# A change to a kernel

A Trainium2 kernel in raw Bass. Each change is traced through the code before it is run; then its result is given, and at the end why.

## The inputs

From the reference program:

~~~python
D_MODEL = 1024
BATCH = 1
SEQ = 256
DEPTH = 2
N_A = DEPTH // 2
N_B = DEPTH - N_A
Q_BLOCK = 128
RMS_EPS = 1e-6
FOX_HEADS = 16
FOX_HEAD_DIM = D_MODEL // FOX_HEADS
FOX_WIDTH = FOX_HEADS * FOX_HEAD_DIM
MLA_HEADS = 16
MLA_NOPE = 64
MLA_ROPE = 32
MLA_V = 64
KV_RANK = 4 * MLA_V
Q_RANK = 12 * MLA_V
ROPE_THETA = 10000.0
D_FF = ((8 * D_MODEL // 3 + 255) // 256) * 256
DEPTH_2 = 1
CHUNK = 64
N_MEM = 256
EPS = 1e-6
SB_HEADS = 8
SB_HEAD_DIM = 64
SB_WIDTH = SB_HEADS * SB_HEAD_DIM
SB_Q_BLOCK = 128
GDN_HEADS = 4
GDN_HEAD_DIM = 128
GDN_WIDTH = GDN_HEADS * GDN_HEAD_DIM
CONV_WIDTH = 4
X_HEADS = 4
X_HEAD_DIM = D_MODEL // X_HEADS
PEER_HEADS = 8
PEER_KEYS = 128
PEER_EXPERTS = PEER_KEYS * PEER_KEYS
PEER_TOPK = 16
PEER_QDIM = 256
PEER_TOKEN_BLOCK = 128
IN_SPLIT_SIZES = (SB_WIDTH, SB_WIDTH, SB_WIDTH, GDN_WIDTH, GDN_WIDTH, GDN_WIDTH, GDN_WIDTH,
                  GDN_HEADS, GDN_HEADS, D_MODEL, D_MODEL)
_drawn_inputs = setup_inputs
def setup_inputs(seed=0):
    out = dict(first_inputs(seed))
    for name, value in second_inputs(seed + 1).items():
        if name != "x":
            out[name + "_2"] = value
    return out
def setup_inputs(seed=0):
    import zlib
    import numpy as np
    out = dict(_drawn_inputs(seed))
    spreads = {}
    factors = {'kv_norm': 4.293,
     'ckv_norm': 3.917,
     'cq_norm': 5.163,
     'gdn_norm_g_2': 4.373,
     'g_cross_2': 6.994,
     'g_mem_2': 6.084,
     'g_final_2': 8.03,
     'g_peer_2': 8.0}
    for name, (base, spread) in spreads.items():
        noise = np.random.default_rng([zlib.crc32(name.encode()), seed]).standard_normal(out[name].shape)
        drawn = base * np.exp(spread * noise) if base else spread * noise
        out[name] = __import__('jax').numpy.asarray(drawn.astype(out[name].dtype))
    for name, factor in factors.items():
        out[name] = (out[name] * factor).astype(out[name].dtype)
    return out
~~~

## The kernel

This version passes the check below. Parts that the changes do not touch are left out, as marked.

~~~python
from contextlib import ExitStack, contextmanager
import numpy as np
import concourse.bass as bass
from concourse import mybir
F32, F32R, U32, I32 = mybir.dt.float32, mybir.dt.float32r, mybir.dt.uint32, mybir.dt.int32
ALU, ACT = mybir.AluOpType, mybir.ActivationFunctionType
AX = mybir.AxisListType.X
ds = bass.ds
P = 128
NT = 2
S = NT * P
D = 1024
# ... lines 13 to 18 left out
PAIRS = 8
KVR, QR, ROPE, NOPE = 256, 768, 32, 64
# ... lines 21 to 70 left out
class Tally:
# ... lines 72 to 74 left out
    def add(self, sem, n=1):
        if self.i is None:
            self.base[sem] = self.base.get(sem, 0) + n
        else:
            self.local[sem] = self.local.get(sem, 0) + n
# ... lines 80 to 83 left out
    def next(self, sem, n=1):
        self.add(sem, n)
        return self.due(sem)
    @contextmanager
    def loop(self, label, n):
        key = f"{self.name}:{label}"
        self.per = self.per_iter.get(key, {})
        with self.eng.Fori(0, n) as i:
            self.i = i
            yield i
        found = {s.name: k for s, k in self.local.items()}
        self.per_iter[key] = found
        for s, k in self.local.items():
            self.base[s] = self.base.get(s, 0) + n * k
        self.local, self.i, self.per = {}, None, {}
def program(nc, a, out, per_iter):
    with ExitStack() as ctx:
        def sb(name, shape, dt=F32):
            return ctx.enter_context(nc.sbuf_tensor(name, shape, dt))
        sems = {}
        def sem(name):
            if name not in sems:
                sems[name] = ctx.enter_context(nc.semaphore(name))
            return sems[name]
# ... lines 108 to 110 left out
        def twin(name, shape):
            at = -(-nc.sbuf_base // 32) * 32
# ... lines 113 to 115 left out
        ps = ctx.enter_context(nc.psum_tensor("ps", [P, 8, 512], F32))
        CT = sb("CT", [P, NCONST])
        SLOT, SLOTR = zip(*(twin(f"SLOT{s}", [P, 4096]) for s in range(4)))
        H = sb("H", [P, NT, D])
        XS = sb("XS", [P, NT, D])
        XT, XTR = twin("XT", [P, KC, S])
# ... lines 122 to 125 left out
        GCOL = sb("GCOL", [P, P])
# ... lines 127 to 131 left out
        def const(name, rows=P):
# ... lines 133 to 149 left out
        KT = arena(512, 2, S)
# ... lines 151 to 177 left out
        PRE = arena(0, 12, S + CONV - 1)
# ... lines 179 to 196 left out
        MEM_PARTS = (XT2R, XTR)
# ... lines 198 to 203 left out
        def upper(s, at, twin_=False):
            return view((SLOTR if twin_ else SLOT)[s][:, at:at + KC * S], KC, S)
        OT_W = OTR[:]
        CK_AT = [(2, D), (0, 2 * D), (0, 2 * D), (3, D)]
# ... lines 208 to 221 left out
        PAIR = [SLOT[j // 2][:, (j % 2) * 2 * D:(j % 2 + 1) * 2 * D] for j in range(4)]
# ... lines 223 to 225 left out
        PAIR += [SLOT[2 + j // 2][:, (j % 2) * 2 * D:(j % 2 + 1) * 2 * D] for j in range(4)] + [OT[:].rearrange("p a b -> p (a b)")]
# ... lines 227 to 234 left out
        ASCR = sb("ASCR", [P, 64])
        POSI = sb("POSI", [P, S], I32)
        full = {r: [sem(f"full_{r}{b}") for b in range(8)] for r in "va"}
        free = {r: [sem(f"free_{r}{b}") for b in range(8)] for r in "va"}
        here = [sem(f"slot_here{s}") for s in range(4)]
        used = [sem(f"slot_used{s}") for s in range(4)]
# ... lines 241 to 245 left out
        def inner(x, n):
            shape = list(x.shape)
            names = "abc"[:len(shape) - 1]
            lhs = " ".join(names[:-1]) + f" ({names[-1]} o)"
            return x.rearrange(f"p {lhs} -> p {' '.join(names)} o", o=1).to_broadcast(shape + [n])
        def outer(x, n):
            return x.rearrange("p (o m) -> p o m", o=1).to_broadcast([x.shape[0], n, x.shape[1]])
# ... lines 253 to 266 left out
        g_at = dict(attn0=0, attn1=8, ffn0=16, ffn1=24, kv=32, ckv=40, cq=42, mix=48, cross=56, mem=64, peer=72, conv=80)
        def gcol(name, k, n):
            o = g_at[name] + k
            return GCOL[:, o:o + n]
        def rows(w, c0, c1):
            return w[:, c0:c1].rearrange("(k p) n -> p k n", p=P)
        x_in, mem_in = a["x"][0].rearrange("(t p) d -> p t d", p=P), a["mem_2"][0].rearrange("(t p) d -> p t d", p=P)
        fw = a["fox_w_in"][0]
        w_in = a["w_in_2"][0]
        w_uk = a["w_uk"].rearrange("(k p) h d -> p k (h d)", p=P)
# ... lines 277 to 289 stand in the diff
            T = Tally(sp, "sp", per_iter)
            def fill(s, *pairs, arrival=here):
                sp.wait_ge(used[s], T.due(used[s]))
                for dst, src in pairs:
                    sp.dma_start(dst, src).then_inc(arrival[s], 16)
                T.add(used[s])
            def slot(s, *shape):
                return view(SLOT[s][:, 0:int(np.prod(shape))], *shape)
            def row_gain(src):
                sp.wait_ge(sem("rowg_used"), T.due(sem("rowg_used")))
                sp.dma_start(ROWG[:], src.to_broadcast([P, D])).then_inc(sem("rowg_here"), 16)
                T.add(sem("rowg_used"))
            def qk(q_src, k_src):
                fill(0, (slot(0, q_src.shape[1], q_src.shape[2]), q_src))
                fill(1, (slot(1, k_src.shape[1], k_src.shape[2]), k_src))
            def kq(q_src, k_src):
                fill(1, (slot(1, k_src.shape[1], k_src.shape[2]), k_src))
                fill(0, (slot(0, q_src.shape[1], q_src.shape[2]), q_src))
            def dyn(w, off, n=P):
                return w[:, ds(off, n)].rearrange("(k p) n -> p k n", p=P)
            def two_tiles(w, c0=0, arrival=here):
                for c in range(2):
                    fill(2 + c, (slot(2 + c, KC, 512), rows(w, c0 + 512 * c, c0 + 512 * c + 512)), arrival=arrival)
            def ffn(l, after={}):
                wg, wu, wd = a["w_gate"][l], a["w_up"][l], a["w_down"][l]
                def blocks(at):
                    for b in range(2):
                        w = slot(b, 2, KC, P)
                        fill(b, (w[:, 0], dyn(wg, at + b * P)), (w[:, 1], dyn(wu, at + b * P)), arrival=raw_here)
                    for b in range(2):
                        fill(2 + b, (SLOT[2 + b][:, 0:D], wd[ds(at + b * P, P), :]), arrival=raw_here)
                ahead = max(after) + 1
                for n_ in range(ahead):
                    blocks(n_ * 256)
                    if n_ in after:
                        after[n_]()
                with T.loop(f"ffn{l}", FB // 2 - ahead) as i:
                    blocks((i + ahead) * 256)
            wckv, wcq = a["w_ckv_2"][0], a["w_cq_2"][0]
            def memory_weights(g):
                s, at = CK_AT[g]
                sp.dma_start(upper(s, at), rows(wckv, S * g, S * g + S)).then_inc(sem("memory_weights"), 16)
            def keep_keys(gs):
                sp.wait_ge(sem("keys_copied"), T.next(sem("keys_copied"), len(gs)))
                for g in gs:
                    sp.dma_start(a["kept_keys"][:, 512 * g:512 * g + 512], CK_KEYS[g]).then_inc(sem("kept"), 16)
                T.add(sem("kept"), 16 * len(gs))
            def keep_memory():
                sp.wait_ge(sem("memory_step"), 2)
                for h in range(2):
                    sp.dma_start(a["kept_memory"][h], MEM_PARTS[h][:].bitcast(F32)).then_inc(sem("kept"), 16)
                T.add(sem("kept"), 32)
# ... lines 342 to 347 stand in the diff
                ks = slice(2 * q, 2 * q + 2)
                sp.dma_start(slot(2, KC, 512)[:, ks, :], rows(fw, 2048, 2560)[:, ks, :]).then_inc(raw_here[q], 16)
                if q == 0:
                    sp.dma_start(WF[:], rows(fw, 3072, 3088)).then_inc(sem("wf_here"), 16)
            sp.dma_start(CT[:, P:], a["consts"][:, P:]).then_inc(sem("const_here"), 16)
            sp.dma_start(BF[:], a["fox_b_f"].to_broadcast([P, 16])).then_inc(sem("const_here"), 16)
            fill(3, (slot(3, KC, 512), rows(fw, 2560, 3072)))
            def pair(i):
                w = slot(i % 2, 2, KC, P)
                fill(i % 2, (w[:, 0], rows(fw, i * P, i * P + P)), (w[:, 1], rows(fw, D + i * P, D + i * P + P)))
# ... lines 358 to 360 left out
            sp.wait_ge(sem("pads_ready"), 1)
            sp.dma_start(KT[64:80, 0, :], CUMT).then_inc(sem("negcum_here"), 16)
            sp.dma_start(KT[0:16, 1, :], CUMT).then_inc(sem("negcum_here"), 16)
            wo = a["fox_w_o"][0]
            for i in range(2, PAIRS):
                pair(i)
                if i == 3:
                    sp.dma_start(MEM, mem_in).then_inc(sem("mem_here"), 16)
                if i < 6:
                    s, ks = 2 + (i - 2) // 2, slice(i % 2 * 4, i % 2 * 4 + 4)
                    if i % 2 == 0:
                        sp.wait_ge(used[s], T.due(used[s]))
                        T.add(used[s])
                    sp.dma_start(slot(s, KC, 512)[:, ks, :], rows(wo, 512 * (s - 2), 512 * (s - 1))[:, ks, :]).then_inc(here[s], 16)
            ffn(0, {1: lambda: memory_weights(0), 4: keep_memory})
            T.add(used[2])
            fill(0, (slot(0, KC, 288), rows(a["w_kv_a"], 0, 288)))
            sp.dma_start(POSI[:], a["positions"].to_broadcast([P, S])).then_inc(sem("pos_here"), 16)
            fill(1, (slot(1, 4, QR), w_dq[:, 0:4, :]))
            fill(3, (WPAD, rows(a["w_krope"], 0, P)), (slot(3, 2, D), w_uv))
            fill(2, (slot(2, 4, QR), w_dq[:, 4:8, :]))
            keep_keys([0])
            def queries(s, src):
                fill(s, (slot(s, QR // P, 2 * P), src), arrival=raw_here)
            def keys(src):
                fill(1, (slot(1, 2, P), src))
            queries(0, rows(w_uq, 0, 2 * P))
# ... lines 388 to 407 stand in the diff
            qk(rows(w_in, 0, P), rows(w_in, SBW, SBW + P))
            keep_keys([2, 3])
            T.add(used[3])
            with T.loop("sb", 3) as i:
                qk(dyn(w_in, i * P + P), dyn(w_in, i * P + (SBW + P)))
            sp.wait_ge(sem("kept"), T.due(sem("kept")))
            for n_, s_ in enumerate((3, 2, 3)):
                fill(s_, (slot(s_, KC, 512), rows(w_in, 1536 + 512 * n_, 2048 + 512 * n_)))
            fill(2, (slot(2, KC, 512), rows(w_in, 3072, 3584)))
            sp.wait_ge(used[0], T.due(used[0]))
            fill(0, (slot(0, KC, 8), rows(w_in, 3584, 3592)))
            for k_, name in enumerate(("gdn_a_log_2", "gdn_dt_bias_2")):
                sp.dma_start(GSM[:, 4 * k_:4 * k_ + 4], a[name].to_broadcast([P, 4])).then_inc(sem("gsm_here"), 16)
            sp.dma_start(GDNG, a["gdn_norm_g_2"].rearrange("o d -> d o")).then_inc(sem("gsm_here"), 16)
            for n_, s_ in enumerate((3, 2, 3, 2)):
                fill(s_, (slot(s_, KC, 512), rows(w_in, 3592 + 512 * n_, 4104 + 512 * n_)))
            fill(0, (slot(0, 4, D), a["w_sb_up_2"][0].rearrange("(k p) n -> p k n", p=P)))
            fill(1, (slot(1, 4, D), a["w_gdn_up_2"][0].rearrange("(k p) n -> p k n", p=P)))
            sp.wait_ge(sem("state_ready"), 1)
            for h in range(2):
                sp.dma_start(XMHL[h].bitcast(F32), a["kept_memory"][h]).then_inc(sem("mem_here"), 16)
            two_tiles(a["w_mix_out_2"][0])
            sp.dma_start(KALL, view(a["kept_keys"], KC, S)).then_inc(sem("mem_here"), 16)
            for s_ in range(2):
                fill(s_, (slot(s_, KC, 512), rows(wckv, D + 512 * s_, D + 512 * s_ + 512)), arrival=raw_here)
            two_tiles(wcq, arrival=raw_here)
            two_tiles(a["w_co_2"][0])
            row_gain(a["g_peer_2"])
            def head_weights(h):
                fill(0, (XT2[:].rearrange("p a b -> p (a b)"), a["w_pq_by_head"][ds(h, 1)].rearrange("o p c -> p (o c)")))
                fill(1, (SUBK[:], a["subkeys_turned"][:, ds(h * 2, 2), :]))
            sp.wait_ge(used[1], T.due(used[1]))
            head_weights(0)
            with T.loop("route", PH - 1) as i:
# ... lines 442 to 452 left out
        def _(pe):
# ... lines 454 to 458 left out
            def take(*banks):
                for b in banks:
                    pe.wait_ge(free["v"][b], T.due(free["v"][b]))
                    pe.wait_ge(free["a"][b], T.due(free["a"][b]))
            evacuated = take
            def release(s):
                pending.append(used[s])
# ... lines 466 to 476 left out
            def tr(outp, src):
                return pe.transpose(outp, src, IDENT)
# ... lines 479 to 505 left out
            def row_tile(s, banks, X, n=512, reader="v"):
                pe.wait_ge(here[s], T.next(here[s], 16))
# ... lines 508 to 555 left out
            def qk_part(s_):
                if s_ == 0:
                    take(0)
                pe.wait_ge(here[s_], T.next(here[s_], 16))
# ... lines 560 to 602 left out
            def grown_group(outp, parts):
                for k, pairs in enumerate(parts):
                    if k % 2 == 0:
                        evacuated(k // 2)
                    for n_, (l, r) in enumerate(pairs):
                        m = pe.matmul(outp, l, r, start=(k == 0 and n_ == 0), stop=(k == len(parts) - 1 and n_ == len(pairs) - 1))
                return m
            def memory_turned():
                pe.wait_ge(sem("memory_step"), T.next(sem("memory_step")))
                for g in range(KC // 2):
                    b = 4 + g
                    take(b)
                    for n_ in range(4):
                        k = 2 * g + n_ // 2
                        m = tr(ps[:, b, n_ * P:(n_ + 1) * P], MEM[:, n_ % 2, k * P:(k + 1) * P])
# ... lines 618 to 621 left out
            def memory_keys(g, b):
                pe.wait_ge(sem("memory_step"), g + 3)
                s, at = CK_AT[g]
                w = (CK_HIGH[g], upper(s, at, True))
                take(b)
                for c in range(2):
                    m = group(ps[:, b, c * S:(c + 1) * S],
                              sum((thirds(lambda h: w[h][:, k, c * P:(c + 1) * P], lambda h: MEM_PARTS[h][:, k, :]) for k in range(KC)), []))
                m.then_inc(full["a"][b], 1)
                T.add(free["a"][b])
            def ffn(l):
                turned(XS, KC, reader="a")
                flush()
                assert not pending
                def blocks(start=False, stop=False):
                    for b in range(2):
                        pe.wait_ge(sem(f"gu_split{b}"), T.next(sem(f"gu_split{b}")))
                        take(4 + b)
                        for g in range(2):
                            parts = [thirds(lambda h: WGU[:, b, h, g, k, :], lambda h: XH[:, h, k, :]) for k in range(KC)]
                            m = (grown_group if start else group)(ps[:, 4 + b, g * S:(g + 1) * S], parts if start else sum(parts, []))
                        m.then_inc(full["a"][4 + b], 1)
                        T.add(free["v"][4 + b])
                    for b in range(2):
                        pe.wait_ge(sem(f"dn_split{b}"), T.next(sem(f"dn_split{b}")))
                        evacuated(4 + b)
                        for t in range(NT):
                            for c in range(2):
                                o_ = 2 * t + c
                                for n_, (l_, r_) in enumerate(thirds(lambda h: HT[:, b, h, t * P:(t + 1) * P],
                                                                     lambda h: WDN[:, b, h, c * 512:(c + 1) * 512])):
                                    m = pe.matmul(ps[:, o_, :], l_, r_, start=(start and b == 0 and n_ == 0), stop=(stop and b == 1 and n_ == 2))
                                if stop and b == 1:
                                    m.then_inc(full["v"][o_], 1)
                                    T.add(free["v"][o_])
                        if not (stop and b == 1):
                            m.then_inc(sem(f"dn_used{b}"), 1)
                blocks(start=True)
                with T.loop(f"ffn{l}", FB // 2 - 2) as i:
                    blocks()
                blocks(stop=True)
                pending.append(sem("dn_used1"))
            pe.wait_ge(sem("ident_here"), T.next(sem("ident_here"), 16))
# ... lines 665 to 674 stand in the diff
            take(4)
            grown_group(ps[0:16, 4, 0:S], [thirds(lambda h: (WFH, WFL)[h][:, k, :], lambda h: XHL[h][:, k, :]) for k in range(KC)]).then_inc(full["v"][4], 1)
            T.add(free["v"][4])
            def logits_back():
                evacuated(4)
# ... lines 680 to 696 left out
            for t in range(NT):
                m = tr(ps[0:16, 5, t * P:(t + 1) * P], CQ[:, t, :])
# ... lines 699 to 709 left out
            def fox_turn():
                evacuated(5)
                take(7)
                for t in range(NT):
                    m = tr(ps[:, 7, t * P:(t + 1) * P], ON[:, t, :])
# ... lines 715 to 723 left out
            def fox_scores():
                evacuated(0, 6)
                for hh in range(2):
                    take(1 + hh)
                    first(pe.matmul(ps[:, 1 + hh, 0:P], QT[:, hh, 0:P], KT[:, hh, 0:P], start=True, stop=True))
                    pe.matmul(ps[:, 1 + hh, P:3 * P], QT[:, hh, P:S], KT[:, hh, :], start=True, stop=True).then_inc(full["v"][1 + hh], 1)
# ... lines 730 to 732 left out
            for i in range(PAIRS - 1):
# ... lines 734 to 768 left out
            pe.wait_ge(here[3], T.next(here[3], 32))
# ... lines 770 to 776 left out
            pe.wait_ge(here[0], T.next(here[0], 16))
# ... lines 778 to 782 left out
            pe.wait_ge(here[1], T.next(here[1], 16))
            pe.wait_ge(here[2], T.next(here[2], 16))
# ... lines 785 to 809 left out
            def mla_proj(grown=False, s=0):
                pe.wait_ge(here[1], T.next(here[1], 16))
# ... lines 812 to 824 left out
            def mla_scores(i):
                evacuated(0, 6)
                for hh in range(2):
                    take(1 + hh)
                    first(pe.matmul(ps[:, 1 + hh, 0:P], QT[:, hh, 0:P], KT[:, hh, 0:P], start=True, stop=True))
                    pe.matmul(ps[:, 1 + hh, P:3 * P], QT[:, hh, P:S], KT[:, hh, :], start=True, stop=True).then_inc(full["v"][1 + hh], 1)
# ... lines 831 to 846 left out
            pe.wait_ge(here[2], T.next(here[2], 16))
# ... lines 848 to 859 left out
            pe.wait_ge(sem("mem_here"), 48)
# ... lines 861 to 867 left out
            pe.wait_ge(here[2], T.next(here[2], 16))
# ... lines 869 to 873 left out
            def sb_scores(i):
                evacuated(0)
                for hh in range(2):
# ... lines 877 to 879 left out
                    pe.matmul(ps[:, 1 + hh, S:3 * P], KT[r, 0, P:S], QT[r, 0, P:S], start=True, stop=True).then_inc(full["v"][1 + hh], 1)
# ... lines 881 to 931 left out
            pe.wait_ge(here[3], T.next(here[3], 16))
# ... lines 933 to 939 left out
            for n_, s_ in ((1, 2), (2, 3)):
                pe.wait_ge(here[s_], T.next(here[s_], 16))
# ... lines 942 to 944 left out
            pe.wait_ge(here[0], T.next(here[0], 16))
# ... lines 946 to 952 left out
            def gate_part(n_, b, ks=range(KC)):
                c, t = n_ // 2, n_ % 2
                s_ = 3 - c % 2
                if ks[0] == 0:
                    if t == 0:
                        pe.wait_ge(here[s_], T.next(here[s_], 16))
# ... lines 959 to 1037 left out
            def up_part(n_, ks):
                c, t = n_ // 2, n_ % 2
                if n_ == 0 and ks[0] == 0:
                    pe.wait_ge(here[0], T.next(here[0], 16))
# ... lines 1042 to 1139 left out
            pe.wait_ge(here[1], T.next(here[1], 16))
# ... lines 1141 to 1146 left out
            for s_ in (2, 3):
                pe.wait_ge(here[s_], T.next(here[s_], 16))
# ... lines 1149 to 1158 left out
            pe.wait_ge(sem("mem_here"), 96)
# ... lines 1160 to 1181 left out
            pe.wait_ge(here[2], T.next(here[2], 16))
# ... lines 1183 to 1187 left out
            pe.wait_ge(here[3], T.next(here[3], 16))
# ... lines 1189 to 1201 left out
            def tile_query(t, banks):
                own = slice(t * P, (t + 1) * P)
                if t == 0:
                    pe.wait_ge(here[0], T.next(here[0], 16))
# ... lines 1206 to 1212 left out
            def tile_match(t, b_):
                own = slice(t * P, (t + 1) * P)
                if t == 0:
                    pe.wait_ge(here[1], T.next(here[1], 16))
# ... lines 1217 to 1242 left out
            def query(q):
                if q == 0:
                    pe.wait_ge(here[0], T.next(here[0], 16))
# ... lines 1246 to 1248 left out
            def match():
                release(0)
                pe.wait_ge(here[1], T.next(here[1], 16))
# ... lines 1252 to 1297 left out
        def _(act):
# ... lines 1299 to 1301 left out
            def signal(name):
                spare.append(len(spare) % 64)
                act.copy(ASCR[:, spare[-1]:spare[-1] + 1], CT[:, 0:1]).then_inc(sem(name) if isinstance(name, str) else name, 1)
            def root(n=NT):
                act.wait_ge(sem("rms_ready"), T.next(sem("rms_ready")))
                act.activation(RS[:, 0:n], RS[:, 0:n], ACT.Sqrt).then_inc(sem("rstd_ready"), 1)
# ... lines 1308 to 1323 left out
            def ot_copy(i, b=2):
                act.wait_ge(full["a"][b], T.next(full["a"][b]))
                act.copy(OT[:, ds(i, 1), :].rearrange("p o s -> p (o s)"), ps[:, b, 0:S]).then_inc(free["a"][b], 1)
            def qk_copy(scale):
                act.wait_ge(full["a"][0], T.next(full["a"][0]))
                act.mul(QT[:, 0, :], ps[:, 0, 0:S], scale)
                act.copy(KT[:, 0, :], ps[:, 0, S:2 * S]).then_inc(free["a"][0], 1)
            def high_gu(b):
                act.wait_ge(raw_here[b], T.next(raw_here[b], 32))
                act.copy(WGU[:, b, 0].rearrange("p g k n -> p (g k n)"), SLOT[b][:, 0:2 * KC * P]).then_inc(sem("high_ready"), 1)
            def high_dn(b):
                act.wait_ge(raw_here[2 + b], T.next(raw_here[2 + b], 16))
                act.wait_ge(sem(f"dn_used{b}"), T.due(sem(f"dn_used{b}")))
                act.copy(WDN[:, b, 0, :], SLOT[2 + b][:, 0:D]).then_inc(sem("high_ready"), 1)
# ... lines 1338 to 1347 left out
            def memory_columns(g):
                b = 4 + g
                act.wait_ge(full["a"][b], T.next(full["a"][b]))
                for k in (2 * g, 2 * g + 1):
                    m = act.activation(XT[:, k, :], ps[:, b, k % 2 * S:k % 2 * S + S], ACT.Copy, scale=gcol("mem", k, 1))
                m.then_inc(free["a"][b], 1)
            def copy_keys(g, b):
                act.wait_ge(full["a"][b], T.next(full["a"][b]))
                act.copy(CK_KEYS[g], ps[:, b, :]).then_inc(free["a"][b], 1)
                signal("keys_copied")
            def ffn(l):
                for b in range(2):
                    high_gu(b)
                if l == 0:
                    memory_columns(0)
                root()
                if l == 1:
                    copy_keys(1, 5)
                high_norm(XH[:, 0], f"ffn{l}")
                if l == 0:
                    for g in range(1, 4):
                        memory_columns(g)
                    signal("memory_scalar")
                for b in range(2):
                    high_dn(b)
                with T.loop(f"ffn{l}", FB // 2 - 1) as i:
                    for b in range(2):
                        gated(b)
                        high_gu(b)
                    for b in range(2):
                        high_dn(b)
                for b in range(2):
                    gated(b)
                act.activation(ASCR[:, 0:1], CT[:, 0:1], ACT.Sqrt)
                for t in range(NT):
                    for c in range(2):
                        act.wait_ge(sem("grown"), T.next(sem("grown")))
# ... lines 1385 to 1393 stand in the diff
            act.activation(XS[:, 1, :], H[:, 1, :], ACT.Square, accum_out=SS[:, 1:2]).then_inc(sem("squared"), 1)
            root()
            act.wait_ge(sem("ident_here"), T.next(sem("ident_here"), 16))
            for credit in (free["a"][3], free["a"][5], free["a"][2], *ring_used):
# ... lines 1398 to 1403 stand in the diff
            def fox_copy(h):
                act.wait_ge(full["a"][0], T.next(full["a"][0]))
                act.copy(QT[64:80, 0, :], IDENT[64:80, ds(h + 64, 1)].to_broadcast([16, S]))
                act.copy(QT[0:16, 1, :], IDENT[0:16, ds(h + 1, 1)].to_broadcast([16, S]))
                act.mul(QT[0:64, 0, :], ps[0:64, 0, 0:S], 0.125)
                act.mul(QT[64:P, 1, :], ps[64:P, 0, 0:S], 0.125).then_inc(free["a"][0], 1)
                act.wait_ge(full["a"][6], T.next(full["a"][6]))
                act.copy(KT[0:64, 0, :], ps[0:64, 6, 0:S])
                act.copy(KT[64:P, 1, :], ps[64:P, 6, 0:S]).then_inc(free["a"][6], 1)
# ... lines 1413 to 1415 left out
            act.wait_ge(sem("pads_ready"), 1)
            fox_copy(0)
            for i in range(PAIRS):
                two_probs()
                if i < PAIRS - 1:
                    fox_copy(2 * i + 2)
                if i == PAIRS - 1:
                    act.wait_ge(sem("rms_ready"), T.next(sem("rms_ready")))
                    act.activation(RS[:, 14:16], RS[:, 14:16], ACT.Sqrt).then_inc(sem("memory_scalar"), 1)
# ... lines 1425 to 1427 left out
                if i in (4, 5):
                    t = i - 4
                    if t == 0:
                        act.wait_ge(sem("mem_here"), T.next(sem("mem_here"), 16))
# ... lines 1432 to 1434 left out
            fox_turned(PAIRS - 1)
            ffn(0)
# ... lines 1437 to 1451 left out
            signal("kva_ready")
# ... lines 1453 to 1459 left out
            signal("kva_ready")
            def high_queries(s):
                act.wait_ge(raw_here[s], T.next(raw_here[s], 16))
                act.copy(Q_HIGH[s], view(SLOT[s][:, 0:6 * 2 * P], 6, 2 * P)).then_inc(sem("high_ready"), 1)
# ... lines 1464 to 1470 left out
            def mla_copy():
                act.wait_ge(full["a"][6], T.next(full["a"][6]))
                act.copy(KT[0:64, 0, :], ps[0:64, 6, 0:S])
                act.copy(KT[64:P, 1, :], ps[64:P, 6, 0:S]).then_inc(free["a"][6], 1)
# ... lines 1475 to 1544 left out
            act.activation(SQ[:], SQ[:], ACT.Sqrt).then_inc(sem("decays_ready"), 1)
# ... lines 1546 to 1576 left out
            def high_columns(s, g):
                if g % 2 == 0:
                    act.wait_ge(raw_here[s], T.next(raw_here[s], 16))
                act.copy(CQ_HIGH[g], columns(SLOT[s], g)).then_inc(sem("high_ready"), 1)
            def high_chunks(c, q):
                if q == 0:
                    act.wait_ge(raw_here[c], T.next(raw_here[c], 16))
                act.copy(V_HIGH[2 * c + q], chunks(SLOT[c], q)).then_inc(sem("high_ready"), 1)
# ... lines 1585 to 1624 left out
            def root_of(t):
                act.wait_ge(sem("rms_ready"), T.next(sem("rms_ready")))
                act.activation(RS[:, t:t + 1], RS[:, t:t + 1], ACT.Sqrt).then_inc(sem("rstd_ready"), 1)
# ... lines 1628 to 1641 left out
            def weigh(t, between=None, after=1, groups=FOURS):
                for g, places in enumerate(groups):
# ... lines 1644 to 1655 left out
            with T.loop("peer", PH - 1) as i:
# ... lines 1657 to 1663 left out
            act.activation(ASCR[:, 0:1], CT[:, 0:1], ACT.Sqrt)
# ... lines 1665 to 1669 left out
            act.activation(RS[:, 1:2], RS[:, 1:2], ACT.Sqrt).then_inc(sem("last_root"), 1)
# ... lines 1671 to 1674 left out
        def _(pool):
# ... lines 1676 to 1678 left out
            pool.memset(KT[64:P, 0, :], 0.0)
            pool.memset(KT[0:64, 1, :], 0.0).then_inc(sem("pads_ready"), 1)
            def quarter(s, g, low=False):
                if s == 2 and not low:
                    pool.wait_ge(raw_here[g], T.next(raw_here[g], 16))
                elif g == 0 or low and g == 2:
                    pool.wait_ge(here[s], T.next(here[s], 16))
                ks = slice(2 * g, 2 * g + 2)
                raw = view(SLOT[s][:], KC, 512)[:, ks, :]
                if not low:
                    pool.tensor_copy(HIGH[s][:, ks, :], raw).then_inc(weight_high, 1)
                    return
# ... lines 1691 to 1697 stand in the diff
                    quarter(s, g)
            for n_ in range(PAIRS):
                p = n_ % 2
                pool.wait_ge(here[p], T.next(here[p], 32))
                pool.tensor_copy(HIGH[p], view(SLOT[p][:, 0:2 * KC * P], 2, KC, P)).then_inc(weight_high, 1)
# ... lines 1703 to 1711 left out
                    m = pool.tensor_tensor(out_[:, ks, :], x[:, ks, :], high[:, ks, :].bitcast(F32), ALU.subtract)
                m.then_inc(sem("memory_step"), 1)
            pool.wait_ge(sem("memory_scalar"), 2)
            pool.tensor_copy(MEM_PARTS[0][:], XT[:]).then_inc(sem("pool_high"), 1)
            pool.wait_ge(sem("pool_high"), T.next(sem("pool_high")))
# ... lines 1717 to 1724 stand in the diff
            pairs = a["peer_uv"]
            def gather(t, first=False):
                pool.wait_ge(sem("expert_ready"), T.next(sem("expert_ready")))
                for j in range(RING):
                    if j == LATE and first:
# ... lines 1730 to 1736 left out
        def _(dve):
# ... lines 1738 to 1740 left out
            def settled(*banks):
                for b in banks:
                    dve.wait_ge(free["v"][b], T.due(free["v"][b]))
# ... lines 1744 to 1749 left out
            def signal(name):
                spare.append(34 + len(spare) % 24)
                dve.tensor_copy(SM[:, spare[-1]:spare[-1] + 1], SM[:, 33:34]).then_inc(sem(name), 1)
            def root_mean(src, w, squared=False):
                if squared:
                    m = TT(SS[:, 0:NT], SS[:, 10:10 + NT], SS[:, 10 + NT:10 + 2 * NT], ALU.add)
                else:
                    for t in range(NT):
                        m = STT(XS[:, t, 0:w], src[:, t, 0:w], 1.0, src[:, t, 0:w], ALU.mult, ALU.mult, accum_out=SS[:, t:t + 1])
# ... lines 1759 to 1761 left out
            def scale_rows(dst, src, w):
                for c0 in range(0, w, 512):
                    part = slice(c0, min(c0 + 512, w))
                    for t in range(NT):
                        m = TS(dst[:, t, part], src[:, t, part], RS[:, t:t + 1], None, ALU.mult)
                    m.then_inc(sem("xs_ready"), 1)
            def scaled(dst, src, w, squared=False):
                root_mean(src, w, squared)
                scale_rows(dst, src, w)
# ... lines 1771 to 1774 left out
            def gained(X, name, n_chunks, banks=(0, 1, 2, 3), X2=None, name2=None):
                for g in range(n_chunks // 2):
                    b = banks[g % len(banks)]
                    dve.wait_ge(full["v"][b], T.next(full["v"][b]))
                    src = view(ps[:, b, :], 2, S)
                    if X2 is not None:
                        TT(X2[:, 2 * g:2 * g + 2, :], src, inner(gcol(name2, 2 * g, 2), S), ALU.mult)
                    TT(X[:, 2 * g:2 * g + 2, :], src, inner(gcol(name, 2 * g, 2), S), ALU.mult).then_inc(free["v"][b], 1)
                    T.add(free["v"][b])
            def norm(name, X=None, X2=None, name2=None, src=None, squared=True):
                scaled(XS, H if src is None else src, D, squared)
# ... lines 1786 to 1840 left out
            def low_gu(b):
                low(WGU[:, b, 1].rearrange("p g k n -> p (g k n)"), SLOT[b][:, 0:2 * KC * P],
                    WGU[:, b, 0].rearrange("p g k n -> p (g k n)")).then_inc(used[b], 1)
                signal(f"gu_split{b}")
            def low_dn(b):
                dve.wait_ge(sem("high_ready"), T.next(sem("high_ready")))
                low(WDN[:, b, 1, :], SLOT[2 + b][:, 0:D], WDN[:, b, 0, :]).then_inc(used[2 + b], 1)
                signal(f"dn_split{b}")
# ... lines 1849 to 1856 left out
            def low_norm(dst, high, name):
                for g in range(4):
# ... lines 1859 to 1863 left out
                    settled(g)
# ... lines 1865 to 1868 left out
            def ffn(l):
                scaled(XS, H, D, squared=True)
                low_norm(XH[:, 1], XH[:, 0], f"ffn{l}")
                for b in range(2):
                    low_dn(b)
                with T.loop(f"ffn{l}", FB // 2 - 1) as i:
                    for b in range(2):
                        gated(b)
                        dve.wait_ge(sem("high_ready"), T.next(sem("high_ready")))
                        low_gu(b)
                    for b in range(2):
                        low_dn(b)
                for b in range(2):
                    gated(b)
                ffn_residual()
# ... lines 1884 to 1889 left out
                dve.wait_ge(sem(f"x_here{t}"), T.next(sem(f"x_here{t}"), 16))
                if t == 0:
                    STT(XS[:, t, :], H[:, t, :], 1.0, H[:, t, :], ALU.mult, ALU.mult, accum_out=SS[:, t:t + 1]).then_inc(chain, 1)
                    dve.wait_ge(chain, T.next(chain))
            dve.wait_ge(sem("squared"), T.next(sem("squared")))
# ... lines 1895 to 1906 stand in the diff
                    dve.wait_ge(weight_high, T.next(weight_high))
                    low(view(SLOTR[s][:], KC, 512)[:, ks, :], view(SLOT[s][:], KC, 512)[:, ks, :], HIGH[s][:, ks, :]).then_inc(split[s], 1)
            def low_pair(i):
                p = i % 2
                dve.wait_ge(weight_high, T.next(weight_high))
                low(view(SLOTR[p][:, 0:2 * KC * P], 2, KC, P), view(SLOT[p][:, 0:2 * KC * P], 2, KC, P), HIGH[p]).then_inc(split[p], 1)
# ... lines 1913 to 1916 left out
            low_norm(XHL[1], XHL[0], "attn0")
# ... lines 1918 to 1926 left out
            settled(5)
# ... lines 1928 to 1931 left out
            signal("logf_ready")
# ... lines 1933 to 1943 left out
            settled(5)
            signal("cumt_ready")
            value(1, 1)
            def fox_scores(i):
                for hh in range(2):
                    dve.wait_ge(full["v"][1 + hh], T.next(full["v"][1 + hh]))
                    STT(LG[:, hh, 0:P], ps[:, 1 + hh, 0:P], CQ[:, 0, ds(i * 2 + hh, 1)], CAUSAL[:, P:2 * P], ALU.add, ALU.add)
                    STT(LG[:, hh, P:3 * P], ps[:, 1 + hh, P:3 * P], CQ[:, 1, ds(i * 2 + hh, 1)], CAUSAL, ALU.add, ALU.add).then_inc(free["v"][1 + hh], 1)
                    T.add(free["v"][1 + hh])
                    settled(1 + hh)
# ... lines 1954 to 1958 left out
            for i in range(PAIRS):
                fox_scores(i)
                attend_tail(i, between=(lambda: low_pair(i + 2)) if i + 2 < PAIRS else None)
                if i:
                    turned_low(i - 1)
                if i == PAIRS - 2:
# ... lines 1965 to 1973 left out
            for g in range(4):
                dve.wait_ge(full["v"][g], T.next(full["v"][g]))
                TT(XT2[:, 2 * g:2 * g + 2, :], view(ps[:, g, :], 2, S), inner(gcol("kv", 2 * g, 2), S), ALU.mult).then_inc(sem("norm_low"), 1)
# ... lines 1977 to 2021 left out
            dve.tensor_copy(KT[0:64, 1, :], KRT[0:64, :]).then_inc(chain, 1)
# ... lines 2023 to 2028 left out
            def low_queries(s):
                dve.wait_ge(sem("high_ready"), T.next(sem("high_ready")))
                low(view(SLOTR[s][:, 0:6 * 2 * P], 6, 2 * P), view(SLOT[s][:, 0:6 * 2 * P], 6, 2 * P), Q_HIGH[s]).then_inc(split[s], 1)
# ... lines 2032 to 2114 left out
            for b in range(6):
                dve.wait_ge(sem("pre_ready"), T.next(sem("pre_ready")))
                for j in range(CONV):
                    for c in (2 * b, 2 * b + 1):
                        tap, src = gcol("conv", j * 12 + c, 1), PRE[:, c, j:j + S]
# ... lines 2120 to 2293 left out
            def low_columns(s, g):
                dve.wait_ge(sem("high_ready"), T.next(sem("high_ready")))
                low(columns(SLOTR[s], g), columns(SLOT[s], g), CQ_HIGH[g]).then_inc(split[s], 1)
            def low_chunks(c, q):
                dve.wait_ge(sem("high_ready"), T.next(sem("high_ready")))
                low(chunks(SLOTR[c], q), chunks(SLOT[c], q), V_HIGH[2 * c + q]).then_inc(split[c], 1)
# ... lines 2300 to 2343 left out
            def tile_norm(t, banks):
# ... lines 2345 to 2354 left out
                for g, b in enumerate(banks):
                    dve.wait_ge(full["v"][b], T.next(full["v"][b]))
                    TT(XT[:, 4 * g:4 * g + 4, t * P:(t + 1) * P], view(ps[:, b, :], 4, P), inner(gcol("peer", 4 * g, 4), P), ALU.mult).then_inc(free["v"][b], 1)
# ... lines 2358 to 2480 left out
            def finish_last():
                half = grown_half(1, 0)
                signal("grown")
                TT(V[:, 0, 0:512], half, ROWG[:, 0:512], ALU.mult).then_inc(sem("gained_half"), 1)
                half = grown_half(1, 1)
                signal("grown")
# ... lines 2487 to 2502 left out
            signal("rowg_used")
            tile_scores(1, 7)
            route(1, ready=True)
            with T.loop("peer", PH - 1) as i:
# ... lines 2507 to 2512 left out
PER_ITER = {
    "sp:ffn0": dict(slot_used0=1, slot_used1=1, slot_used2=1, slot_used3=1),
    "sp:mla": dict(slot_used0=1, slot_used1=2, slot_used3=1),
    "sp:ffn1": dict(slot_used0=1, slot_used1=1, slot_used2=1, slot_used3=1),
    "sp:sb": dict(slot_used0=1, slot_used1=1),
    "sp:cross": dict(slot_used0=1, slot_used1=1),
    "sp:route": dict(slot_used0=1, slot_used1=1),
    "pe:ffn0": dict(gu_split0=1, free_v4=1, gu_split1=1, free_v5=1, dn_split0=1, dn_split1=1),
    "pe:mla": dict(free_v1=2, free_v2=2, slot_here1=32, free_a6=2, pair_split=1, free_v0=2, probs_ready=4, free_a3=2, free_a4=2,
# ... lines 2522 to 2525 left out
    "pe:cross": dict(free_v1=1, slot_here0=16, free_a0=1, slot_here1=16, free_a6=1, probs_ready=1, free_a3=1, free_a5=1, free_v4=1),
    "pe:peer": dict(slot_here0=16, free_a4=1, diag_ready=32, free_a5=1, slot_here1=16, free_v7=1),
    "act:ffn0": dict(full_a4=1, raw_here0=32, full_a5=1, raw_here1=32, raw_here2=16, dn_used0=1, raw_here3=16, dn_used1=1),
    "act:mla": dict(max_ready=4, full_a6=2, raw_here3=16, full_a3=2, full_a4=2, full_a2=2, raw_here0=16),
    "act:ffn1": dict(full_a4=1, raw_here0=32, full_a5=1, raw_here1=32, raw_here2=16, dn_used0=1, raw_here3=16, dn_used1=1),
    "act:sb": dict(absz_ready=2, act_chain=2, full_a0=1, expo_ready=2, full_a6=1),
    "act:cross": dict(max_ready=1, full_a0=1, full_a6=1, full_a3=1, full_a5=1),
    "act:peer": dict(full_a4=1, dots_ready=8, av_ready=8, full_a5=1, best_ready=2),
    "dve:ffn0": dict(silu_ready=2, dve_chain=4, free_v4=1, high_ready=4, free_v5=1),
    "dve:mla": dict(full_v1=2, free_v1=2, full_v2=2, free_v2=2, high_ready=2, full_v0=2, free_v0=2, probs_ready=4, dve_chain=2,
        full_v5=2, free_v5=2),
    "dve:ffn1": dict(silu_ready=2, dve_chain=4, free_v4=1, high_ready=4, free_v5=1),
    "dve:sb": dict(full_v1=1, free_v1=1, full_v2=1, free_v2=1, ln_ready=2, dve_chain=2, full_v3=1, free_v3=1, full_v4=1, free_v4=1,
        full_v5=1, free_v5=1),
    "dve:cross": dict(full_v1=1, free_v1=1, probs_ready=1, dve_chain=1, full_v4=1, free_v4=1),
    "dve:peer": dict(gathered0=32, gathered1=32, gathered2=32, gathered3=32, gate_exp=2, dve_chain=32, gelu_ready=8, gathered4=32,
# ... lines 2542 to 2551 stand in the diff
    nc = bacc.Bacc("TRN2", target_bir_lowering=False, num_devices=1)
    arrays, aps = {}, {}
    for name in _INS:
        arrays[f"in_{name}"] = np.ascontiguousarray(inputs[name])
    arrays["in_consts"] = constant_table()
    turned = np.asarray(inputs["peer_subkeys_2"])[0].transpose(3, 0, 1, 2).reshape(P, 2 * PH, P)
    arrays["in_subkeys_turned"] = np.ascontiguousarray(turned)
    arrays["in_w_krope"] = np.ascontiguousarray(np.tile(np.asarray(inputs["w_kv_a"])[:, KVR:], (1, P // ROPE)))
    uq = np.asarray(inputs["mla_w_uq"])[0].reshape(QR, PAIRS, 2, NOPE + ROPE)
    nope, rope = uq[..., :NOPE], uq[..., NOPE:]
# ... lines 2562 to 2567 stand in the diff
    for name, v in arrays.items():
        aps[name[3:]] = nc.dram_tensor(name, v.shape, mybir.dt.from_np(v.dtype), kind="ExternalInput").ap()
    out = nc.dram_tensor("out_0", (1, S, D), F32, kind="ExternalOutput").ap()
    aps["kept_memory"] = nc.dram_tensor("kept_memory", (2, P, KC, S), F32, kind="Internal").ap()
    aps["kept_keys"] = nc.dram_tensor("kept_keys", (P, KC * S), F32, kind="Internal").ap()
    program(nc, aps, out, PER_ITER)
    r = run_bass_kernel_spmd(nc, [arrays], core_ids=[0])
    return r.results[0]["out_0"]
~~~

## The check

Each version is built for the chip and then run in the instruction-level simulator with its race detector on. The run must end, and the outputs must be finite and agree with the reference within bounds. A version can fail by a data race, a semaphore race, a deadlock, NaN or inf, wrong values, a read of memory that it has not written, or a refusal by the build. The simulator fills memory that was never written with NaN and refuses most reads of bytes that still belong to an earlier tile.

## Change 1, to the kernel above

~~~diff
--- before.py
+++ after.py
@@ -277,13 +277,6 @@
         w_uv = a["w_uv"].rearrange("(k p) h d -> p k (h d)", p=P)
         w_uq = a["w_uq_by_pair"]
         w_dq = a["mla_w_dq"][0].rearrange("(k p) n -> p k n", p=P)
-        def flat_rows(x):
-            while len(x.shape) > 1:
-                x = x.rearrange("a b -> (a b)") if len(x.shape) == 2 else x.rearrange("a b c -> (a b c)")
-            return x.rearrange("(r c) -> r c", c=P)
-        GAINS = [(n_, flat_rows(a[src])) for n_, src in (
-            ("attn0", "attn_norm"), ("ffn0", "ffn_norm"), ("kv", "kv_norm"), ("ckv", "ckv_norm"), ("cq", "cq_norm"), ("mix", "g_mix_2"),
-            ("cross", "g_cross_2"), ("mem", "g_mem_2"), ("peer", "g_peer_2"), ("conv", "gdn_conv_2"))]
         block = ctx.enter_context(nc.Block())
         @block.sync
         def _(sp):
@@ -342,6 +335,7 @@
             sp.dma_start(IDENT, a["consts"][:, 0:P]).then_inc(sem("ident_here"), 16)
             for t in range(NT):
                 sp.dma_start(H[:, t, :], x_in[:, t, :]).then_inc(sem(f"x_here{t}"), 16)
+            sp.dma_start(SLOT[0][:, 0:P], a["norm_rows"]).then_inc(here[0], 16)
             T.add(used[0])
             T.add(used[2])
             for q in range(4):
@@ -388,20 +382,18 @@
             keys(w_uk[:, :, 0:P])
             queries(3, rows(w_uq, 2 * P, 4 * P))
             keys(w_uk[:, :, P:2 * P])
+            def memory_back(h):
+                sp.dma_start(MEM_PARTS[h][:].bitcast(F32), a["kept_memory"][h]).then_inc(sem("mem_here"), 16)
             sp.wait_ge(sem("kept"), T.due(sem("kept")))
-            for h in range(2):
-                sp.dma_start(MEM_PARTS[h][:].bitcast(F32), a["kept_memory"][h]).then_inc(sem("mem_here"), 16)
-            memory_weights(1)
-            with T.loop("mla", PAIRS // 2 - 1) as i:
-                for n_, s in enumerate((0, 3)):
-                    queries(s, dyn(w_uq, i * 4 * P + (4 + 2 * n_) * P, 2 * P))
-                    keys(w_uk[:, :, ds(i * 2 * P + (2 + n_) * P, P)])
+            for i in range(2, PAIRS):
+                queries(i % 2 * 3, rows(w_uq, i * 2 * P, i * 2 * P + 2 * P))
+                keys(w_uk[:, :, i * P:i * P + P])
+                if i in (2, 4):
+                    memory_back(i // 2 - 1)
+                if i == 3:
+                    memory_weights(1)
             two_tiles(a["mla_w_o"][0])
-            def last_memory_weights():
-                memory_weights(2)
-                memory_weights(3)
-                keep_keys([1])
-            ffn(1, {0: lambda: T.add(used[0]), 1: last_memory_weights})
+            ffn(1, {0: lambda: T.add(used[0]), 1: lambda: memory_weights(2), 2: lambda: keep_keys([1]), 4: lambda: memory_weights(3)})
             row_gain(a["final_norm"].rearrange("(o d) -> o d", o=1))
             sp.wait_ge(sem("kept"), T.due(sem("kept")))
             fill(2, (slot(2, KC, 512), rows(w_in, 1024, 1536)))
@@ -665,10 +657,10 @@
             T.add(free["a"][3])
             T.add(free["a"][5])
             T.add(free["a"][2])
-            pe.wait_ge(here[0], T.next(here[0], 16 * len(GAINS)))
-            take(0)
-            tr(ps[:, 0, 0:P], SLOT[0][:, 0:P]).then_inc(full["v"][0], 1)
-            T.add(free["v"][0])
+            pe.wait_ge(here[0], T.next(here[0], 16))
+            take(7)
+            tr(ps[:, 7, 0:P], SLOT[0][:, 0:P]).then_inc(full["v"][7], 1)
+            T.add(free["v"][7])
             release(0)
             turned(XS, KC, reader="a")
             pe.wait_ge(sem("wf_here"), T.next(sem("wf_here"), 16))
@@ -1385,9 +1377,8 @@
                         m = act.activation(XS[:, t, c * 512:(c + 1) * 512], H[:, t, c * 512:(c + 1) * 512], ACT.Square,
                                            accum_out=SS[:, 10 + NT * c + t:11 + NT * c + t])
                 m.then_inc(sem("squared"), 1)
-            for name, src in GAINS:
-                r0 = g_at[name]
-                act.dma_start(SLOT[0][r0:r0 + src.shape[0], 0:P], src).then_inc(here[0], 16)
+            act.wait_ge(sem("pads_ready"), 1)
+            act.activation(ASCR[64:P, 0:1], KT[64:P, 0, 0:1], ACT.Sqrt)
             for q in range(4):
                 T.add(raw_here[q], 16)
             act.wait_ge(sem("x_here1"), T.next(sem("x_here1"), 16))
@@ -1398,6 +1389,7 @@
                 signal(credit)
             act.wait_ge(sem("wf_here"), 16)
             act.copy(WFH, WF[:]).then_inc(sem("norm_high"), 1)
+            act.wait_ge(sem("gcol_ready"), 1)
             high_norm(XHL[0], "attn0")
             act.wait_ge(sem("absz_ready"), T.next(sem("absz_ready")))
             softplus_part(LF2[:]).then_inc(sem("ln_ready"), 1)
@@ -1691,7 +1683,7 @@
                 pool.tensor_copy(HIGH[s][:, ks, :], raw).then_inc(sem("pool_high"), 1)
                 pool.wait_ge(sem("pool_high"), T.next(sem("pool_high")))
                 pool.tensor_tensor(view(SLOTR[s][:], KC, 512)[:, ks, :], raw, HIGH[s][:, ks, :].bitcast(F32), ALU.subtract).then_inc(split[s], 1)
-            T.add(here[0], 16 * len(GAINS))
+            T.add(here[0], 16)
             pool.wait_ge(sem("pads_ready"), 1)
             for s in (2, 3):
                 for g in range(4):
@@ -1717,8 +1709,7 @@
             low_halves(MEM_PARTS[1], XT, MEM_PARTS[0])
             for g in range(4):
                 s, at = CK_AT[g]
-                if g != 3:
-                    pool.wait_ge(sem("memory_weights"), T.next(sem("memory_weights"), 16 if g < 2 else 32))
+                pool.wait_ge(sem("memory_weights"), T.next(sem("memory_weights"), 16))
                 pool.tensor_copy(CK_HIGH[g], upper(s, at)).then_inc(sem("pool_high"), 1)
                 pool.wait_ge(sem("pool_high"), T.next(sem("pool_high")))
                 low_halves(upper(s, at, True), upper(s, at), CK_HIGH[g])
@@ -1895,12 +1886,13 @@
             TS(RS[:, 0:NT], SS[:, 0:NT], 1.0 / D, EPS, ALU.mult, ALU.add).then_inc(chain, 1)
             dve.wait_ge(chain, T.next(chain))
             dve.reciprocal(RS[:, 0:NT], RS[:, 0:NT]).then_inc(sem("rms_ready"), 1)
-            dve.wait_ge(full["v"][0], T.next(full["v"][0]))
-            dve.tensor_copy(GCOL[:], ps[:, 0, 0:P]).then_inc(free["v"][0], 1)
-            T.add(free["v"][0])
             dve.wait_ge(sem("rstd_ready"), T.next(sem("rstd_ready")))
             scale_rows(XS, H, D)
-            settled(0)
+            dve.wait_ge(full["v"][7], T.next(full["v"][7]))
+            dve.tensor_copy(GCOL[:], ps[:, 7, 0:P]).then_inc(free["v"][7], 1)
+            T.add(free["v"][7])
+            settled(7)
+            signal("gcol_ready")
             def low_quarters(s):
                 for g in range(4):
                     ks = slice(2 * g, 2 * g + 2)
@@ -2542,10 +2534,17 @@
         gathered5=32, gathered6=32, gathered7=32, gathered8=32, gathered9=32, gathered10=32, gathered11=32, gathered12=32,
         gathered13=32, gathered14=32, gathered15=32, full_v7=1, free_v7=1, best_ready=2),
 }
-_INS = ["x", "positions", "attn_norm", "ffn_norm", "w_gate", "w_up", "w_down", "fox_w_in", "fox_b_f", "fox_w_o", "kv_norm", "w_kv_a",
-        "ckv_norm", "w_uk", "w_uv", "mla_w_dq", "cq_norm", "mla_w_o", "final_norm", "mem_2", "g_mix_2", "w_in_2",
-        "gdn_conv_2", "gdn_a_log_2", "gdn_dt_bias_2", "gdn_norm_g_2", "w_sb_up_2", "w_gdn_up_2", "w_mix_out_2", "g_cross_2", "g_mem_2",
+_INS = ["x", "positions", "w_gate", "w_up", "w_down", "fox_w_in", "fox_b_f", "fox_w_o", "w_kv_a",
+        "w_uk", "w_uv", "mla_w_dq", "mla_w_o", "final_norm", "mem_2", "w_in_2",
+        "gdn_a_log_2", "gdn_dt_bias_2", "gdn_norm_g_2", "w_sb_up_2", "w_gdn_up_2", "w_mix_out_2",
         "w_cq_2", "w_ckv_2", "w_co_2", "g_peer_2", "g_final_2"]
+def norm_rows(inputs):
+    rows = np.zeros((P, P), np.float32)
+    for at, name in ((0, "attn_norm"), (16, "ffn_norm"), (32, "kv_norm"), (40, "ckv_norm"), (42, "cq_norm"), (48, "g_mix_2"),
+                     (56, "g_cross_2"), (64, "g_mem_2"), (72, "g_peer_2"), (80, "gdn_conv_2")):
+        flat = np.asarray(inputs[name]).reshape(-1, P)
+        rows[at:at + flat.shape[0]] = flat
+    return rows
 def kernel(**inputs):
     import concourse.bacc as bacc
     from concourse.bass_utils import run_bass_kernel_spmd
@@ -2562,6 +2561,7 @@
     swapped = np.concatenate([rope[..., ROPE // 2:], rope[..., :ROPE // 2]], 3)
     by_pair = [nope[:, :, 0], rope[:, :, 0], swapped[:, :, 0], rope[:, :, 1], swapped[:, :, 1], nope[:, :, 1]]
     arrays["in_w_uq_by_pair"] = np.ascontiguousarray(np.concatenate(by_pair, 2).reshape(QR, PAIRS * 2 * P))
+    arrays["in_norm_rows"] = norm_rows(inputs)
     by_head = np.asarray(inputs["w_pq_2"])[0].reshape(KC, P, PH, 2, P).transpose(2, 1, 3, 0, 4)
     arrays["in_w_pq_by_head"] = np.ascontiguousarray(by_head.reshape(PH, P, 2 * KC * P))
     arrays["in_peer_uv"] = np.concatenate([np.asarray(inputs["peer_u_2"])[0], np.asarray(inputs["peer_v_2"])[0]], 1)
~~~

### Trace

1. The hunks, in order.
   - `flat_rows` and `GAINS` go.
   - SP adds one DMA of `a["norm_rows"]` into `SLOT[0][:, 0:P]`, with 16 on `here[0]`.
   - SP's `mla` loop is unrolled. The two `kept_memory` reloads and `memory_weights(1)` are spread over it. In `ffn(1)`, `memory_weights(2)`, `keep_keys([1])` and `memory_weights(3)` move to blocks 1, 2 and 4.
   - PE waits 16 instead of 160 and transposes the gains into bank 7 instead of bank 0.
   - ACT loses ten DMAs, gains a Sqrt of `KT[64:P, 0, 0:1]` into `ASCR[64:P, 0:1]`, and later waits `gcol_ready`.
   - Pool counts 16 on `here[0]`, and waits 16 on `memory_weights` for each g.
   - DVE copies bank 7 to `GCOL` after `scale_rows`, then signals `gcol_ready`.
   - The host builds `norm_rows`, and ten names leave `_INS`.

2. Host table. Row starts are 0, 16, 32, 40, 42, 48, 56, 64, 72, 80, equal to `g_at`. Sizes follow: two 1024-wide norms give 16 rows each, kv 8, ckv 256/128 = 2, cq 768/128 = 6, the next four 8 each, and conv 4·1536/128 = 48, ending at 128. Every row is defined, and `aps[name[3:]]` yields `norm_rows`. All printed reads of the removed names were in `GAINS`. The `[128, 128]` source matches the destination, so layout is right.

3. `here[0]` counts. SP's new DMA brings 16, PE waits `T.next(here[0], 16)`, and Pool adds 16 before its pair waits. Pair 0 adds 32, so Pool's wait for n_=0 is 48. Can pair 0 arrive early and fill PE's 16? `fill(0, ...)` in `pair` waits `used[0]` for 1, because SP did `T.add(used[0])`. PE does `release(0)` after the transpose, so pair 0 follows the gains' reader. Closed.

4. Bank 7. PE: `take(7)` with nothing due, then `tr(...).then_inc(full["v"][7], 1)` and `T.add(free["v"][7])`. DVE: `wait_ge(full["v"][7], 1)`, copy with `free["v"][7]` +1, and the matching `T.add`. The next printed use, `fox_turn`, does `take(7)` and so waits that 1. Bank 0 loses one credit on both engines, so `turned` starts with no v-credit owed for it. VectorE reading PSUM into SBUF in fp32 is legal.

5. Does the reorder close a cycle? DVE now does `scale_rows` before waiting for bank 7. PE transposes the gains before `turned`, needing only `ident_here` and `here[0]`, neither of which waits for DVE. ACT supplies `rstd_ready` from `root()` before it waits on `gcol_ready`. Every chain runs forward.

6. `GCOL` visibility. DVE runs `settled(7)`, which waits for its own copy's increment, then `signal("gcol_ready")`. ACT waits for 1 before `high_norm(XHL[0], "attn0")`. Later DVE reads also follow `settled(7)`, which answers the skill page's warning that DRAIN does not make a same-engine read-after-write safe. `signal` reads `SM[:, 33:34]`, and this is now an earlier signal than the printed `logf_ready`. The initialisation of that column is in left-out lines, so this cannot be settled here.

7. ACT's new Sqrt. Pool writes `KT[64:P, 0, :]` with 0.0, and the next memset carries `pads_ready`. The core owning each of partitions 64..127 takes its first memset before its share of the second, and the second completes only when all eight cores report. So the wait for 1 covers the read, and sqrt(0) is finite. Could SP's `KT[64:80, 0, :]` DMA overwrite it during the read? Its source `CUMT` comes from the cumulative gates, which need ACT's `ln_ready`, issued later in ACT's strict FIFO; the exact SP wait is in left-out lines 358 to 360. ACT's own `fox_copy` comes later still. `ASCR` column 0 is scratch written by ACT.

8. Unrolled MLA. First trip i=2: slot 0, w_uq from 512; the old loop gave 4P = 512. i=3: slot 3, 768; old 6P = 768. Last i=7: slot 3, 1792; old 2·512+768 = 1792. Keys: i·128, old 256 for the first and 896 for the last. Waits come through the same `fill`, and straight-line counts go to `base`. The unused `sp:mla` entry is never read by printed code.

9. Memory reloads. `MEM_PARTS` is XT2R/XTR. Both reloads are still after the `kept` wait, only later than before, so older readers of these buffers have had longer. PE needs `mem_here` 48 = 16 + 16 + 16, the full sum, so sharing the semaphore is harmless. The later 96 = 48 + 32 + 16 also holds.

10. `memory_weights(1)` goes to slot 0 columns 2048..4095, while queries use 0..1535. `memory_weights(2)` overwrites that place. It follows block 1's `fill(0)`, whose due count includes the extra `T.add(used[0])`, still placed after block 0. Part 3 uses slot 3 columns 1024..3071, while down blocks use 0..1023; the w_o tile was cleared by block 0's `used[3]` wait. `ahead` is 5, as `ffn(0)` has, leaving 11 − 5 = 6 loop trips, so all blocks are covered.

11. `keep_keys([1])` waits `keys_copied` 2, produced in ACT's `ffn(1)` by `copy_keys(1, 5)` before the gated blocks. PE's memory keys for g=1 need only weights 1. No cycle, and SP still waits all of `kept` afterwards.

12. Pool's split wait. For g=2 the threshold is 48, and for g=3 it is 64. Can part 3's early increments meet 48? Part 3 is issued after blocks 2, 3 and 4, whose `used` waits come from weight splitting. No printed line makes SP wait for part 2. The Trainium skill warns that two DMAs in flight on one semaphore allow exactly this, so the separation is by intervening work and not by a printed wait. This is a true weakness.

13. Does it bite here? Three blocks of FFN, each throttled by slot consumption, lie between the issues, so part 2 has normally long landed. The kernel already waits 16 then 32 on `here[2]` for the two w_o halves, with only another pair's `used` wait between them, and that version passes. That is evidence that such a pair on one SP queue can be accepted, though not proof of safety. Pairs (0,1) and (1,2) are separated: by `keys_copied` in `keep_keys([0])`, and by PE's release behind `memory_step`.

14. Weighing. Counts, banks, addresses and waits agree. The riskiest access is Pool's read of weights 2 under threshold 48; the second is the earlier DVE `signal`, whose source column is initialised in unseen lines. No certain failure was found. The forecast is a pass, with a semaphore race the most likely alternative.

Verdict before the run: it passes the check (chance of passing: 69 in 100).

### Result

The version passed the check.

## Why change 1 passed

A near version read memory that it had not written, or went out of bounds:

~~~text
RuntimeError: Attempt to read data for sbuf tensor ASCR (id: 44) accessed memory that's uninitialized
~~~

From that version to this one:

~~~diff
--- before.py
+++ after.py
@@ -1378,5 +1378,6 @@
                                            accum_out=SS[:, 10 + NT * c + t:11 + NT * c + t])
                 m.then_inc(sem("squared"), 1)
-            act.activation(ASCR[:, 0:1], ASCR[:, 1:2], ACT.Sqrt)
+            act.wait_ge(sem("pads_ready"), 1)
+            act.activation(ASCR[64:P, 0:1], KT[64:P, 0, 0:1], ACT.Sqrt)
             for q in range(4):
                 T.add(raw_here[q], 16)
@@ -2534,7 +2535,7 @@
         gathered13=32, gathered14=32, gathered15=32, full_v7=1, free_v7=1, best_ready=2),
 }
-_INS = ["x", "positions", "attn_norm", "ffn_norm", "w_gate", "w_up", "w_down", "fox_w_in", "fox_b_f", "fox_w_o", "kv_norm", "w_kv_a",
-        "ckv_norm", "w_uk", "w_uv", "mla_w_dq", "cq_norm", "mla_w_o", "final_norm", "mem_2", "g_mix_2", "w_in_2",
-        "gdn_conv_2", "gdn_a_log_2", "gdn_dt_bias_2", "gdn_norm_g_2", "w_sb_up_2", "w_gdn_up_2", "w_mix_out_2", "g_cross_2", "g_mem_2",
+_INS = ["x", "positions", "w_gate", "w_up", "w_down", "fox_w_in", "fox_b_f", "fox_w_o", "w_kv_a",
+        "w_uk", "w_uv", "mla_w_dq", "mla_w_o", "final_norm", "mem_2", "w_in_2",
+        "gdn_a_log_2", "gdn_dt_bias_2", "gdn_norm_g_2", "w_sb_up_2", "w_gdn_up_2", "w_mix_out_2",
         "w_cq_2", "w_ckv_2", "w_co_2", "g_peer_2", "g_final_2"]
 def norm_rows(inputs):
~~~

The easiest place to break is ACT's new Sqrt, its first activation in the shown lines. The skill pages say every switch of table set costs about 2.7 µs, so this is likely an early table load, with its value discarded; the purpose is not run.

The near version issued `act.activation(ASCR[:, 0:1], ASCR[:, 1:2], ACT.Sqrt)`. No printed write to `ASCR` column 1 precedes it: `signal` writes such columns only later. The message names `ASCR` as uninitialized, which fits that read. The simulator's rule that bytes must be written before they are read decides the case.

This version reads `KT[64:P, 0, 0:1]` instead. Pool's `pool.memset(KT[64:P, 0, :], 0.0)` writes exactly those partitions. The next memset carries `pads_ready`, and `act.wait_ge(sem("pads_ready"), 1)` stands before the read. Counted from each operand's start, both 64-partition memsets use cores 0 to 3, and each core takes the first before the second, so the second's completion covers the first. The output is narrowed to `ASCR[64:P, 0:1]`, matching the input partitions. The square root of 0 is finite.

The moved gains also hold: DVE's `settled(7)` and `signal("gcol_ready")` precede ACT's `high_norm`.

On a chip. No chip run of this version is shown, and a pass in the simulator leaves that open.

The trace in hindsight. Step 7 closed the near version's fault with the memset and `pads_ready`.

Step 12 is false at "No printed line makes SP wait for part 2". Block 3's `fill(0)` waits for `used[0]` through block 2, hence for block 2's full `raw_here[0]`. Those 128-partition loads follow part 2 on SP's queue over the same 16 engines, and by the skill page each increment lands after every earlier write of its engine. So part 2 lands before part 3 is issued, which also answers step 13's doubt.

Step 11's "need only weights 1" is false: `memory_keys` also reads `MEM_PARTS`, reloaded under `mem_here` 48.

Step 1's "ten names leave `_INS`" is false: nine leave, since `g_peer_2` stays for `row_gain`.

Steps 6 and 7 rested partly on left-out lines. The pass settles, in the simulator, step 6's doubt about `SM[:, 33:34]`.

To carry over. When a dummy activation is added early in an engine's stream, check that its input bytes were written, and waited for, before that point, even if its result is discarded.
